# Hybrid retention, mLSTM and S5 block with split-precision feed-forward

A Trainium2 kernel in Tile, and a series of changes to it. Each change is traced through the code, then its result is given.

The kernel computes one block for 512 tokens of width 2048, with features on partitions and tokens along the free dimension. Weight blocks other than those of `w_down` stream from `wall` through `wblk`, which splits each into F32R high and low parts, and `mm3` sums three TensorE products in a PSUM bank. Twelve retention and mLSTM heads and the S5 steps are interleaved with the projections through `at` and `tick`. In the feed-forward, `up` makes four squared-relu tiles per trip, `forms` builds seven combinations, and `down` multiplies them with quarters of `w_down` in a Winograd scheme that `gather` sums into `accs`. Semaphores and slots follow from tracked reads and writes of tiles, and PSUM is divided by `PB` into eight banks under four tags.

## The inputs

The reference program's inputs, by name, type and shape:

~~~text
x: float32 [1, 512, 2048]
p: float32 [1, 1, 512, 256]
positions: int32 [1, 512]
w_in: float32 [1, 2048, 6668]
mlstm_conv_w: float32 [1, 4, 1536]
mlstm_conv_b: float32 [1, 1536]
mlstm_i_bias: float32 [1, 6]
mlstm_f_bias: float32 [1, 6]
ret_norm_w: float32 [1, 768]
mlstm_norm_w: float32 [1, 768]
s5_lambda_re: float32 [1, 32, 64]
s5_lambda_im: float32 [1, 32, 64]
s5_log_dt: float32 [1, 32]
s5_B_re: float32 [1, 32, 64, 16]
s5_B_im: float32 [1, 32, 64, 16]
s5_C_re: float32 [1, 32, 16, 64]
s5_C_im: float32 [1, 32, 16, 64]
s5_D: float32 [1, 512]
s5_glu_w: float32 [1, 512, 512]
s5_glu_b: float32 [1, 512]
w_out: float32 [1, 2048, 2048]
ln1_w: float32 [1, 2048]
ln1_b: float32 [1, 2048]
w_up: float32 [1, 2048, 8192]
w_down: float32 [1, 8192, 2048]
w_gate: float32 [1, 2048, 2048]
w_ple: float32 [1, 256, 2048]
ln2_w: float32 [1, 2048]
ln2_b: float32 [1, 2048]
~~~

## The kernel

This version passes the check below. Parts that the changes do not touch are left out, as marked.

~~~python
from contextlib import ExitStack, nullcontext
import numpy as np
import concourse.bass as bass
import concourse.tile as tile
from concourse import mybir
from concourse._compat import with_exitstack
F32 = mybir.dt.float32
F32R = mybir.dt.float32r
I32 = mybir.dt.int32
AF = mybir.ActivationFunctionType
ALU = mybir.AluOpType
MUL, ADD, SUB, MAX, MIN = ALU.mult, ALU.add, ALU.subtract, ALU.max, ALU.min
PSUM = bass.MemoryType.PSUM
DRAM = bass.MemoryType.DRAM
D = 2048
S = 512
KT = D // 128
HD = 128
NH = 6
C = 128
NC = S // C
FF = 4 * D
FT = FF // 128
SW = 512
NS = 16
EPS = 1e-5
ALPHA = 2.0 ** 0.25
MAGIC = 12582912.0
INV2PI = 0.15915494309189535
def _cut(v, bits=12):
    m, e = np.frexp(v)
    return float(np.ldexp(np.round(m * 2.0 ** bits), e - bits))
# ... lines 33 to 38 left out
TWOPI = 6.283185
NB = 68
AT = (1, 3, 3, 5, 5, 7, 7, 9, 11, 15)
AT_LAST = (1, 3, 3, 5, 5, 6, 7, 7, 8, 10)
GF = 4
S5_AT = [int(20 + 4.6 * s) for s in range(NS)]
V_CONV, V_GB, V_RN, V_MN, V_LRE, V_LIM, V_LDT, V_SD, V_GLB = 0, 60, 61, 67, 73, 89, 105, 121, 125
V_LN1W, V_LN1B, V_LN2W, V_LN2B, NV = 129, 145, 161, 177, 193
K_MASK, K_DEC, K_QD, K_KD, K_IOTA, K_INVF, K_ID, NK = 0, 128, 896, 1664, 1670, 1738, 1740, 1868
def _pack(w, m, kb):
    k, n = w.shape
    return w.reshape(k // (kb * 128), kb, 128, n // (m * 128), m * 128).transpose(3, 0, 2, 1, 4).reshape(-1, 128, kb * m * 128)
ORDER = [x for h in range(NH) for x in (h, NH + h)][:-1] + [12, 13, 14, 15, 11]
W_SU = 0
W_GATE = W_SU + 8
W_HEAD = W_GATE + 2
W_GLU = W_HEAD + 12 * 4 * 2
W_OUT = W_GLU + 2
W_PLE = W_OUT + 32
W_UP = W_PLE + 4
W_DOWN = W_UP + 128
W_G = W_DOWN + 128
NW = W_G + 32
@with_exitstack
def hybrid_block_kernel(ctx: ExitStack, tc: tile.TileContext, xT, pT, pos, wall, vec, cst, s5b, s5c, out):
    nc = tc.nc
    V, A, G, P = nc.vector, nc.scalar, nc.gpsimd, nc.tensor
    def pool(name, bufs=1, **kw):
        return ctx.enter_context(tc.tile_pool(name=name, bufs=bufs, **kw))
# ... lines 68 to 74 left out
    PB = dict(mm=2, bu=2, ya=1, wk=3)
    def bank(tag):
        return pp.tile([128, S], F32, tag=tag, bufs=PB[tag], name=tag)
    def abuf(name):
        return act.tile([128, S], F32R, tag="a", name=name)
    def stt(out, in0, scalar, in1, op0, op1, e=None, tmp=None):
        if e is G:
            t = out if tmp is None else tmp
            ts(t, in0, scalar, None, op0, e=G)
            tt(out, t, in1, op1, G)
        else:
            V.scalar_tensor_tensor(out=out, in0=in0, scalar=scalar, in1=in1, op0=op0, op1=op1)
    def tt(out, a, b, op, e=None):
        (e or V).tensor_tensor(out=out, in0=a, in1=b, op=op)
    def ts(out, a, s1, s2, op0, op1=None, e=None):
        if op1 is None:
            (e or V).tensor_scalar(out=out, in0=a, scalar1=s1, scalar2=None, op0=op0)
        else:
            (e or V).tensor_scalar(out=out, in0=a, scalar1=s1, scalar2=s2, op0=op0, op1=op1)
    def acp(out, in_, scale=1.0):
        return A.activation(out=out, in_=in_, func=AF.Copy, scale=scale)
    def split(x, hi, lo):
        acp(hi, x)
        pools["dve"] = V.tensor_tensor(out=lo, in0=x, in1=hi, op=SUB).ins
    def wblk(i, parts=1):
        with tc.high_priority(2000):
            raw = wrp.tile([128, 1024], F32, tag="raw", name="raw")
            wh = whp.tile([128, 1024], F32R, tag="wh", name="wh")
            wl = wlp.tile([128, 1024], F32R, tag="wl", name="wl")
            for p in range(parts):
                sl = slice(p * 1024 // parts, (p + 1) * 1024 // parts)
                nc.sync.dma_start(out=raw[:, sl], in_=wall[i][:, sl])
                split(raw[:, sl], wh[:, sl], wl[:, sl])
        return wh, wl
    def mm3(ps, wh, wl, xh, xl, start, stop):
        P.matmul(out=ps, lhsT=wh, rhs=xh, start=start, stop=False)
        P.matmul(out=ps, lhsT=wh, rhs=xl, start=False, stop=False)
        pools["pe"] = P.matmul(out=ps, lhsT=wl, rhs=xh, start=False, stop=stop).ins
# ... lines 113 to 115 left out
    def at(t, f):
        steps.setdefault(t, []).append(f)
    def tick():
        for f in steps.pop(now[0], []):
            f()
        now[0] += 1
    def gemm(i, banks, acts, m, kb, n=None, sl=slice(0, S)):
        n = n or KT
        for b in range(n // kb):
            if i == W_SU:
                xload(2 * b)
            wh, wl = wblk(i + b, 2 if i + b == W_SU else 1)
            if i == W_SU:
                xload(2 * b + 1)
            js, qs = range(m), range(kb)
            for j, q in [(j, q) for j in js for q in qs] if n == kb else [(j, q) for q in qs for j in js]:
                k, w = b * kb + q, slice((q * m + j) * 128, (q * m + j + 1) * 128)
                xh, xl = (a[:, sl] for a in acts[k])
                mm3(banks[j], wh[:, w], wl[:, w], xh, xl, k == 0, k == n - 1)
            tick()
    hpi = cp.tile([128, 1], F32, name="hpi")
    V.memset(hpi, 1.5707963)
    warm = cp.tile([128, 1], F32, name="warm")
    acp(warm, hpi)
    vv = cp.tile([128, NV], F32, name="vv")
    ident = cp.tile([128, 128], F32, name="ident")
    nmean = cp.tile([128, S], F32, name="nmean")
    xs = []
    right, xpool = ExitStack(), ExitStack()
    hp = right.enter_context(tc.tile_pool(name="heads", bufs=1, side="right"))
    xp = xpool.enter_context(tc.tile_pool(name="xr", bufs=5, side="right"))
    def xload(k):
        with tc.high_priority(2000):
            xr = xp.tile([128, S], F32, tag="xr", name="xr")
            nc.sync.dma_start(out=xr, in_=xT[k])
            xh, xl = abuf(f"xh{k}"), abuf(f"xl{k}")
            split(xr, xh, xl)
            xs.append((xh, xl))
    ydr = dr.tile([KT, 128, S], F32, name="ydr")
    udr = dr.tile([4, 2, 128, S], F32R, name="udr")
    rows = dr.tile([NH, 2, NC, C], F32, name="rows")
    pldr = dr.tile([KT, 128, S], F32, name="pldr")
    x1dr = dr.tile([KT, 128, S], F32, name="x1dr")
    def rsqrt(pl, v, n):
        r = pl.tile([128, n], F32, tag="rs_r", name="rs_r")
        u = pl.tile([128, n], F32, tag="rs_u", name="rs_u")
        ui, ri = u.bitcast(I32), r.bitcast(I32)
        ts(ui, v.bitcast(I32), 1, None, ALU.logical_shift_right)
        ts(ri, ui, -1, 0x5F3759DF, MUL, ADD)
        for _ in range(3):
            stt(u, r, -0.5, r, MUL, MUL)
            tt(u, u, v, MUL)
            stt(r, u, 1.5, r, ADD, MUL)
        return r
    def turns(pl, ang, shape, pre, e):
        def T(n, dt=F32):
            return pl.tile(shape, dt, name=pre + n)
        ah = T("ah", F32R)
        al, p, f, g = T("al"), T("p"), T("f"), T("g")
        def frac(src, c, dst):
            ts(p, src, c, None, MUL, e=e)
            ts(dst, p, MAGIC, None, ADD, e=e)
            ts(dst, dst, MAGIC, None, SUB, e=e)
            tt(dst, p, dst, SUB, e)
# ... lines 180 to 194 left out
    def sincos(pl, v, w, outs, shape, pre):
        s = pl.tile(shape, F32, name=pre + "s")
# ... lines 197 to 208 left out
    def apool(name, bufs=1, **kw):
        return pha.enter_context(tc.tile_pool(name=name, bufs=bufs, **kw))
    ac = apool("aconst")
    kk = ac.tile([128, K_ID], F32, name="kk")
    cosr = ac.tile([128, S], F32, name="cosr")
    sinr = ac.tile([128, S], F32, name="sinr")
    bre = ac.tile([128, NS, 32], F32, name="bre")
    bim = ac.tile([128, NS, 32], F32, name="bim")
    mag = ac.tile([128, NS], F32, name="mag")
    bs = ac.tile([128, NS, NB], F32, name="bs")
    bc = ac.tile([128, NS, NB], F32, name="bc")
    nsn = ac.tile([128, NS, 3], F32, name="nsn")
    cvw = ac.tile([128, 60], F32, name="cvw")
    hw = ac.tile([128, 12], F32, name="hw")
    RT = ac.tile([128, 3, 128], F32, name="RT")
    setx = ExitStack()
    sp = setx.enter_context(tc.tile_pool(name="set", bufs=1))
    def T(n, shape=(128, NS), dt=F32):
        return sp.tile(list(shape), dt, name="z" + n)
    H = S // 2
    pi = sp.tile([128, H], I32, name="pi")
# ... lines 230 to 233 left out
    def consts():
        nc.sync.dma_start(out=vv, in_=vec)
        for i in range(2):
            nc.sync.dma_start(out=pi[64 * i:64 * i + 64], in_=pos[i * H:(i + 1) * H].partition_broadcast(64))
        nc.sync.dma_start(out=kk, in_=cst[:, :K_ID])
        nc.sync.dma_start(out=ident, in_=cst[:, K_ID:K_ID + 128])
        nc.sync.dma_start(out=Bs, in_=s5b)
    def rotary_tables():
        pf = sp.tile([128, H], F32, name="pf")
# ... lines 243 to 278 left out
    def small():
        a = T("a0")
        tt(rden, lre, lre, MUL)
        tt(a, lim, lim, MUL)
        tt(rden, rden, a, ADD)
        V.reciprocal(out=rden, in_=rden)
        ts(cvw[:, :30], vv[:, V_CONV:V_CONV + 30], 0.5, None, MUL)
        ts(cvw[:, 30:], vv[:, V_CONV + 30:V_CONV + 60], 0.5 * HD ** -0.5, None, MUL)
        ts(hw, vv[:, V_RN:V_RN + 12], 0.5, None, MUL)
# ... lines 288 to 323 left out
    for f, (th, tl) in enumerate((("kT", "qT"), ("dm", "qd"), ("sT", "on"), ("ktok", "vt"))):
        uh = hp.tile([128, S], F32R, tag=th, bufs=1, name="uh")
        ul = hp.tile([128, S], F32R, tag=tl, bufs=1, name="ul")
# ... lines 327 to 374 left out
    def gate_columns():
        rp = bank("wk")
        for i, r in enumerate((g, e, t)):
            P.transpose(rp[:, i * C:(i + 1) * C], r, ident)
        acp(RT.rearrange("p k c -> p (k c)"), rp[:, :3 * C])
    at(14, gate_columns)
    def ht(tag, shape=(128, S), dt=F32, bufs=1):
        return hp.tile(list(shape), dt, tag=tag, bufs=bufs, name=tag)
    def zt(tag, shape=(128, S), dt=F32, bufs=1):
        return pools["s5"].tile(list(shape), dt, tag=tag, bufs=bufs, name=tag)
    def ch(ap):
        return ap.rearrange("p (c t) -> p c t", c=NC)
    gl = []
    ybank = {}
    def s5_tile(s, t0):
# ... lines 390 to 416 left out
        def inputs():
            tp = bank("wk")
            for j in range(2):
                P.transpose(tp[:, 128 * j:128 * j + 128], q["st"][:, j].rearrange("p a b -> p (a b)"), ident)
            q["bt"] = zt("bt", (128, 256), F32R)
            acp(q["bt"], tp[:, :256])
# ... lines 423 to 452 left out
        def outputs():
# ... lines 454 to 461 left out
            if s % 2 == 1:
                if s % 4 == 1:
                    ybank["y"] = zt("yt")
                r = slice(32 * (s % 4) - 32, 32 * (s % 4) + 32)
                y = ybank["y"][r]
                V.tensor_copy(out=y, in_=yb[0:64])
# ... lines 468 to 475 left out
    def s5_out(f, y):
# ... lines 477 to 488 left out
        gh, gl_ = zt(f"gh{f}", dt=F32R), zt(f"gl{f}", dt=F32R)
        split(y, gh, gl_)
        gl.append((gh, gl_))
    def glu():
        for p in range(2):
            gb_ = [bank("mm"), bank("mm")]
            gemm(W_GLU + p, gb_, gl, 2, 4, 4)
            for j in range(2):
                f = 2 * p + j
# ... lines 498 to 504 left out
                ts(y, y, 0.25, None, MUL)
                nc.sync.dma_start(out=ydr[12 + f], in_=y)
    def tmajor(src, name):
        tp = bank("wk")
        for c in range(NC):
            P.transpose(tp[:, c * C:(c + 1) * C], src[:, c * C:(c + 1) * C], ident)
        return tp
    def rotary(ps, name):
        a, b = ht("ta"), ht("tb")
        with tc.high_priority(200):
            acp(b[0:64], ps[64:128])
            acp(b[64:128], ps[0:64])
            tt(a, ps, cosr, MUL)
        tt(b, b, sinr, MUL)
        r = ht(name)
        tt(r, a, b, ADD)
        return r
    def scores(kT, qT):
        sc = bank("wk")
        for c in range(NC):
            cs = slice(c * C, (c + 1) * C)
            P.matmul(out=sc[:, cs], lhsT=kT[:, cs], rhs=qT[:, cs], start=True, stop=True)
        return sc
    def norm_stats(src):
        bn = ht("bn", (128, NC, 6))
        ag = ht("ag", (128, NC, 2))
        for c in range(NC):
            V.bn_stats(out=bn[:, c], in_=src[c])
        for c in range(NC):
            V.bn_aggr(out=ag[:, c], in_=bn[:, c])
        return ag[:, :, 0], ag[:, :, 1]
    def normed(src, mu, sc):
        nb = ht("nb", (128, NC))
        stt(nb, mu, -1.0, sc, MUL, MUL)
        o = ht("on", (128, NC, C))
        for c in range(NC):
            A.activation(out=o[:, c], in_=src[c], func=AF.Identity, scale=sc[:, c:c + 1], bias=nb[:, c:c + 1])
        return o
    def normed_T(o):
        tp = bank("wk")
        for c in range(NC):
            P.transpose(tp[:, c * C:(c + 1) * C], o[:, c], ident)
        return tp
    def finish(i, y):
        if i == 11:
            yh, yl = abuf("yh"), abuf("yl")
            split(y, yh, yl)
            ys.append((yh, yl))
        else:
            nc.sync.dma_start(out=ydr[i], in_=y)
    def head(w, ts_, fs):
        b = []
        t0 = now[0]
        for t, f in zip(ts_, fs):
            at(t0 + t, lambda f=f: f(b))
        for j in range(4):
            b.append(bank("mm"))
            gemm(w + 2 * j, [b[j]], xs, 1, 8)
    def v_rows(q):
        tp = tmajor(q["vs"], "v")
        vt = q["vt"] = ht("vt", (128, NC, C + 1))
        acp(vt[:, :, :C], ch(tp))
    def ret_head(h, w):
        cd = float(np.float32(np.exp(np.log(1.0 - 2.0 ** (-5.0 - h)) * C)))
        q = {}
        def k0(b):
            q["k"] = rotary(b[0], "kT")
        def k1(b):
            tp = tmajor(q["k"], "k")
            q["kd"] = ht("ktok", (128, NC, C))
            acp(q["kd"].rearrange("p c t -> p (c t)"), tp, kk[:, K_KD + h:K_KD + h + 1])
        def q0(b):
            q["q"] = rotary(b[1], "qT")
        def q1(b):
            sc = scores(q["k"], q["q"])
            q["s"] = ht("sT", (128, NC, C))
            dec = kk[:, K_DEC + h * C:K_DEC + (h + 1) * C].unsqueeze(1).to_broadcast([128, NC, C])
            tt(q["s"], ch(sc), dec, MUL)
            q["qd"] = ht("qd", (128, NC, C))
            qdc = kk[:, K_QD + h * C:K_QD + (h + 1) * C].unsqueeze(1).to_broadcast([128, NC, C])
            tt(q["qd"], ch(q["q"]), qdc, MUL)
        def v0(b):
            q["vs"] = ht("ta")
            acp(q["vs"], b[2])
        def v1(b):
            v_rows(q)
        def g0(b):
            t = ht("ta")
            g = q["g"] = ht("tg")
            A.activation(out=t, in_=b[3], func=AF.Tanh, scale=0.5)
            stt(g, t, 1.0, b[3], ADD, MUL)
        def kv(b):
            vt = q["vt"]
            kv = bank("wk")
            St = q["St"] = ht("St", (128, NC - 1, C + 1))
            for c in range(NC - 1):
                P.matmul(out=kv[:, c * C:(c + 1) * C], lhsT=q["kd"][:, c], rhs=vt[:, c, :C], start=True, stop=True)
            V.tensor_copy(out=St[:, 0, :C], in_=kv[:, 0:C])
            for c in range(1, NC - 1):
                stt(St[:, c, :C], St[:, c - 1, :C], cd, kv[:, c * C:(c + 1) * C], MUL, ADD)
        def o0(b):
            ob = bank("wk")
            vt, St = q["vt"], q["St"]
            for c in range(NC):
                cs = slice(c * C, (c + 1) * C)
                P.matmul(out=ob[:, cs], lhsT=q["s"][:, c], rhs=vt[:, c, :C], start=True, stop=(c == 0))
                if c:
                    P.matmul(out=ob[:, cs], lhsT=q["qd"][:, c], rhs=St[:, c - 1, :C], start=False, stop=True)
            src = [ob[:, c * C:(c + 1) * C] for c in range(NC)]
            mu, var = norm_stats(src)
            ve = ht("ve", (128, NC))
            ts(ve, var, EPS, None, ADD)
            q["o"] = normed(src, mu, rsqrt(hp, ve, NC))
        def o1(b):
            y = ht("y")
            stt(y, normed_T(q["o"]), hw[:, h:h + 1], q["g"], MUL, MUL)
            finish(h, y)
        head(w, AT, (k0, k1, q0, q1, v0, v1, g0, kv, o0, o1))
    def conv_silu(ps, j, name):
        a, t = ht("ta"), ht("tb")
        w_ = cvw[:, 5 * j:5 * j + 5]
        with tc.high_priority(200):
            A.activation(out=a, in_=ps, func=AF.Identity, scale=w_[:, 3:4], bias=w_[:, 4:5])
            for d in (1, 2, 3):
                stt(a[:, d:], ps[:, :S - d], w_[:, 3 - d:4 - d], a[:, d:], MUL, ADD)
        A.activation(out=t, in_=a, func=AF.Tanh, scale=1.0 if j < NH else HD ** 0.5)
        r = ht(name)
        stt(r, t, 1.0, a, ADD, MUL)
        return r
    def ml_head(h, w):
        q = {}
        def row(b):
            q["mb"], q["wb"] = ht("mb"), ht("wb")
            for i, t in enumerate((q["mb"], q["wb"])):
                nc.sync.dma_start(out=t, in_=rows[h, i].rearrange("c t -> (c t)").partition_broadcast(128))
        def k0(b):
            q["k"] = conv_silu(b[0], NH + h, "kT")
        def k1(b):
            tp = tmajor(q["k"], "k")
            q["kw"] = ht("ktok", (128, NC, C))
            for c in range(NC):
                acp(q["kw"][:, c], tp[:, c * C:(c + 1) * C], RT[:, 1, 32 * c + h:32 * c + h + 1])
            dm = q["dm"] = ht("dm", (128, NC, C))
            tt(dm, ch(q["mb"]), kk[:, K_MASK:K_MASK + C].unsqueeze(1).to_broadcast([128, NC, C]), ADD)
            for c in range(NC):
                A.activation(out=dm[:, c], in_=dm[:, c], func=AF.Exp, bias=RT[:, 0, 32 * c + h:32 * c + h + 1])
        def q0(b):
            q["q"] = conv_silu(b[1], h, "qT")
        def q1(b):
            sc = scores(q["k"], q["q"])
            q["s"] = ht("sT", (128, NC, C))
            tt(q["s"], ch(sc), q["dm"], MUL)
            q["qd"] = ht("qd", (128, NC, C))
            tt(q["qd"], ch(q["q"]), ch(q["wb"]), MUL)
        def v0(b):
            q["vs"] = ht("ta")
            acp(q["vs"], b[2])
        def v1(b):
            v_rows(q)
            V.memset(q["vt"][:, :, C:C + 1], 1.0)
        def g0(b):
            q["g"] = ht("tg")
            A.activation(out=q["g"], in_=b[3], func=AF.Tanh, scale=0.5)
        def kv(b):
            vt, wb = q["vt"], q["wb"]
            kv = bank("wk")
            St = q["St"] = ht("St", (128, NC - 1, C + 1))
            for c in range(NC - 1):
                P.matmul(out=kv[:, c * 129:(c + 1) * 129], lhsT=q["kw"][:, c], rhs=vt[:, c], start=True, stop=True)
            V.tensor_copy(out=St[:, 0], in_=kv[:, 0:129])
            for c in range(1, NC - 1):
                stt(St[:, c], St[:, c - 1], wb[:, (c + 1) * C - 1:(c + 1) * C], kv[:, c * 129:(c + 1) * 129], MUL, ADD)
        def o0(b):
            obs = [bank("wk"), bank("wk")]
            vt, St = q["vt"], q["St"]
            for c in range(NC):
                o = obs[c // 2][:, (c % 2) * 129:(c % 2) * 129 + 129]
                P.matmul(out=o, lhsT=q["s"][:, c], rhs=vt[:, c], start=True, stop=(c == 0))
                if c:
                    P.matmul(out=o, lhsT=q["qd"][:, c], rhs=St[:, c - 1], start=False, stop=True)
            src = [obs[c // 2][:, (c % 2) * 129:(c % 2) * 129 + C] for c in range(NC)]
            mu, var = norm_stats(src)
            dn, ve = ht("dn", (128, NC)), ht("ve", (128, NC))
            for i in range(2):
# ... lines 689 to 696 left out
            tt(rs, rs, dn, MUL)
            q["o"] = normed(src, mu, rs)
        def o1(b):
            y, y2 = ht("tb"), ht("y")
            acp(y, normed_T(q["o"]), hw[:, NH + h:NH + h + 1])
            stt(y2, q["g"], 1.0, y, ADD, MUL)
            finish(NH + h, y2)
        at(now[0], lambda: row(None))
        head(w, AT if h < NH - 1 else AT_LAST, (k0, k1, q0, q1, v0, v1, g0, kv, o0, o1))
    ys = []
    for s in range(NS):
        s5_tile(s, S5_AT[s])
    for i in range(12):
        if i == 11:
            glu()
        (ret_head, ml_head)[i % 2](i // 2, W_HEAD + 8 * i)
    pha.close()
    bp = pool("bconst")
    stage = ExitStack()
    def spool(name, bufs=1, **kw):
        return stage.enter_context(tc.tile_pool(name=name, bufs=bufs, **kw))
    accp = spool("acc", KT)
    rp_ = spool("tmp", 2)
    onec = bp.tile([128, 1], F32, name="onec")
    V.memset(onec, 1.0)
    sd = bp.tile([128, S], F32, name="sd")
    sq = accp.tile([128, S], F32, tag="sq", bufs=1, name="sq")
    def tmp(tag, dt=F32, bufs=2):
        return rp_.tile([128, S], dt, tag=tag, bufs=bufs, name=tag)
    def col_mean(src, name, c0=0, c1=NC):
        ps = bank("wk")
        n = c1 - c0
        for c in range(n):
            P.matmul(out=ps[:, c:c + 1], lhsT=src[:, (c0 + c) * C:(c0 + c + 1) * C], rhs=onec, start=True, stop=True)
        m = bp.tile([128, n], F32, tag=name, name=name)
        ts(m, ps[:, :n], 1.0 / D, None, MUL)
        return m
    def row_bcast(col, ps, n):
        for c in range(n):
            P.matmul(out=ps[:, c * C:(c + 1) * C], lhsT=col[:, c:c + 1].to_broadcast([128, 128]), rhs=ident, start=True, stop=True)
    def ln_coeffs(c0=0, c1=NC):
        n = c1 - c0
        mu, m2 = col_mean(sd, "mu", c0, c1), col_mean(sq, "m2", c0, c1)
        t = bp.tile([128, n], F32, tag="lt", name="lt")
        tt(t, mu, mu, MUL)
        stt(t, m2, EPS, t, ADD, SUB)
        rs = rsqrt(bp, t, n)
        stt(t, mu, -1.0, rs, MUL, MUL)
        a, b = bank("wk"), bank("wk")
        row_bcast(rs, a, n)
        row_bcast(t, b, n)
        return a[:, :n * C], b[:, :n * C]
    def ln_apply(z, ab, k, w, b):
        t = tmp("q")[:, :z.shape[1]]
        A.activation(out=t, in_=ab[1], func=AF.Identity, scale=vv[:, w + k:w + k + 1], bias=vv[:, b + k:b + k + 1])
        tt(z, z, ab[0], MUL)
        stt(z, z, vv[:, w + k:w + k + 1], t, MUL, ADD)
    def accumulate(d, first, sl=slice(0, S)):
        q = tmp("q")[:, sl]
        A.activation(out=q, in_=d, func=AF.Square)
        if first:
            V.tensor_copy(out=sd[:, sl], in_=d)
            V.tensor_copy(out=sq[:, sl], in_=q)
        else:
            tt(sd[:, sl], sd[:, sl], d, ADD)
            tt(sq[:, sl], sq[:, sl], q, ADD)
    for i in ORDER[:-1]:
        yr = tmp("r", bufs=3)
        nc.sync.dma_start(out=yr, in_=ydr[i])
        yh, yl = abuf("yh"), abuf("yl")
        split(yr, yh, yl)
        ys.append((yh, yl))
    acc = []
    for gidx in range(8):
        tag = ("mm", "bu")[gidx % 2]
        b = [bank(tag), bank(tag)]
        gemm(W_OUT + gidx * 4, b, ys, 2, 4, KT)
        for j in range(2):
            k = 2 * gidx + j
            xr = tmp("xr")
            nc.scalar.dma_start(out=xr, in_=xT[k])
            z = accp.tile([128, S], F32, tag="acc", name="acc")
            t = tmp("t")
            stt(t, xr, ALPHA, nmean, MUL, ADD)
            with tc.high_priority(200):
                tt(z, t, b[j], ADD)
            acc.append(z)
            accumulate(z, k == 0)
        if gidx == 0:
# ... lines 786 to 788 left out
    for k in range(2):
        xr = tmp("xr")
        nc.scalar.dma_start(out=xr, in_=pT[k])
        ph, pl_ = (hfp.tile([128, S], F32R, tag="h" + n, name="p" + n) for n in "hl")
        split(xr, ph, pl_)
        pls.append((ph, pl_))
    ab = ln_coeffs()
    with tc.issue_after(pools["pe"]):
        for gidx in range(4):
            b = [bank("mm"), bank("mm"), bank("bu"), bank("bu")]
            gemm(W_PLE + gidx, b, pls, 4, 2, 2)
            for j in range(4):
                t = tmp("t")
                acp(t, b[j], 0.5)
                nc.scalar.dma_start(out=pldr[4 * gidx + j], in_=t)
    x1 = []
    for k in range(KT):
        z = acc[k]
        ln_apply(z, ab, k, V_LN1W, V_LN1B)
        xh, xl = abuf("x1h"), abuf("x1l")
        split(z, xh, xl)
        x1.append((xh, xl))
        nc.sync.dma_start(out=x1dr[k], in_=z)
    stage.close()
    ffp = spool("ff")
    accs = {}
    def up(c, g, hs):
        b = [bank("mm"), bank("mm")]
        for i in range(4):
            wh, wl = wblk(W_UP + (2 * c + g) * 4 + i)
            for q in range(4):
                for j in range(2):
                    k, w = 4 * i + q, slice((2 * q + j) * 128, (2 * q + j + 1) * 128)
                    mm3(b[j], wh[:, w], wl[:, w], *x1[k], k == 0, k == KT - 1)
            if i < 3:
                yield
        for j in range(2):
            r = ffp.tile([128, S], F32, tag="r", bufs=4, name="r")
            with tc.high_priority(400):
                A.activation(out=r, in_=b[j], func=AF.Relu)
                A.activation(out=r, in_=r, func=AF.Square)
            hs.append(r)
        yield
    T2 = S // 2
    A11, A12, A22, S1, S2, S3, S4 = range(7)
    def forms(a, b):
        fh = ffp.tile([128, 7 * T2], F32R, tag="fh", bufs=2, name="fh")
        fl = ffp.tile([128, 7 * T2], F32R, tag="fl", bufs=2, name="fl")
        s = ffp.tile([128, 4 * T2], F32, tag="fs", bufs=1, name="fs")
        p = [s[:, i * T2:(i + 1) * T2] for i in range(4)]
        tt(p[0], a[:, T2:], b[:, T2:], ADD)
        tt(p[1], p[0], a[:, :T2], SUB)
        tt(p[2], a[:, :T2], a[:, T2:], SUB)
        tt(p[3], b[:, :T2], p[1], SUB)
        split(a[:, :T2], fh[:, :T2], fl[:, :T2])
        split(b, fh[:, T2:3 * T2], fl[:, T2:3 * T2])
        split(s, fh[:, 3 * T2:], fl[:, 3 * T2:])
        return fh, fl
    def down(c, p, fs):
        i = W_DOWN + (2 * c + p) * 4
        with tc.high_priority(2000):
            raw = []
            for j in range(4):
                t = ffp.tile([128, 1024], F32, tag="raw", bufs=4, name="rawd")
                nc.sync.dma_start(out=t, in_=wall[i + j])
                raw.append(t)
        b11, b12, b22, b21 = raw
        def product(form, src, banks, first):
            with tc.high_priority(2000):
                wh = whp.tile([128, 1024], F32R, tag="wh", name="wh")
                wl = wlp.tile([128, 1024], F32R, tag="wl", name="wl")
                split(src, wh, wl)
            for t in range(2):
                o = slice(form * T2 + t * C, form * T2 + (t + 1) * C)
                for q in range(2):
                    w = slice(q * S, (q + 1) * S)
                    (fh, fl), st = fs[q], first and q == 0
                    for x, y in ((fh, wh), (fh, wl), (fl, wh)):
                        P.matmul(out=banks[t], lhsT=x[:, o], rhs=y[:, w], start=st, stop=x is fl and q == 1, skip_group_check=not first)
                        st = False
        def gather(name, banks):
            for t in range(2):
                with tc.high_priority(400):
                    if (p, name, t) not in accs:
                        z = accs[p, name, t] = ffp.tile([128, S], F32, tag="acc", bufs=20, name="acc")
                        V.tensor_copy(out=z, in_=banks[t])
                    else:
                        z = accs[p, name, t]
                        tt(z, z, banks[t], ADD)
        def less(dst, x, y):
            with tc.high_priority(2000):
                tt(dst, x, y, SUB)
        ba = [bank("bu"), bank("bu")]
        product(A11, b11, ba, True)
        gather("p1", ba)
        yield
        less(b12, b12, b11)
        bc_ = [bank("wk"), bank("wk")]
        product(S1, b12, bc_, True)
        gather("c22", bc_)
        yield
        less(b12, b22, b12)
        bb = [bank("ya"), bank("wk")]
        product(S2, b12, bb, True)
        gather("c12", bb)
        yield
        product(A12, b21, ba, False)
        gather("c11", ba)
        yield
        less(b11, b12, b11)
        product(S3, b11, bb, False)
        gather("c22", bb)
        yield
        product(S4, b22, bc_, False)
        gather("c12", bc_)
        yield
        less(b21, b21, b12)
        product(A22, b21, bb, False)
        gather("c21", bb)
        yield
    rr = []
    def result(p):
        for n in ("c12", "c21", "c22"):
            for t in range(2):
                tt(accs[p, n, t], accs[p, n, t], accs[p, "p1", t], ADD)
        for j in range(8):
            k = 8 * p + j
            xr = ffp.tile([128, S], F32, tag="r", bufs=4, name="x1r")
            nc.sync.dma_start(out=xr, in_=x1dr[k])
            tp = bank("mm")
            for t in range(NC):
                src = accs[p, f"c{t // 2 + 1}{j // 4 + 1}", t % 2]
                P.transpose(tp[:, t * C:(t + 1) * C], src[:, (j % 4) * C:(j % 4 + 1) * C], ident)
            z = ffp.tile([128, S], F32, tag="r", bufs=4, name="z")
            stt(z, xr, ALPHA, tp, MUL, ADD)
            xh, xl = abuf("rh"), abuf("rl")
            split(z, xh, xl)
            rr.append((xh, xl))
            if k == 0:
                V.tensor_copy(out=sd, in_=z)
            else:
                tt(sd, sd, z, ADD)
    NF = FT // 4
    hs = []
    for g in range(2):
        for _ in up(0, g, hs):
            pass
    for c in range(NF):
        fs = [forms(hs[2 * q], hs[2 * q + 1]) for q in range(2)]
        nx = []
        for p in range(2):
            d, u = down(c, p, fs), up(c + 1, p, nx) if c + 1 < NF else iter(())
            for i, _ in enumerate(d):
                if i % 2 == 0:
                    next(u, None)
        hs = nx
    result(0)
    result(1)
    stage.close()
    accp = spool("acc2", KT)
    rp_ = spool("tmp2", 2)
    acc = [accp.tile([128, S], F32, tag="acc", name="acc") for _ in range(KT)]
    sq = accp.tile([128, S], F32, tag="sq", bufs=1, name="sq")
    mx = col_mean(sd, "mu")
    ts(mx, mx, -1.0, None, MUL)
    mb = bank("wk")
    row_bcast(mx, mb, NC)
    acp(nmean, mb)
    def gate(g, sl):
        tag = ("mm", "bu")[g % 2]
        b = [bank(tag)[:, sl], bank(tag)[:, sl]]
        gemm(W_G + g * 4, b, rr, 2, 4, sl=sl)
        for j in range(2):
            k = 2 * g + j
            z = acc[k][:, sl]
            pt, t = tmp("xr")[:, sl], tmp("t")[:, sl]
            nc.scalar.dma_start(out=pt, in_=pldr[k][:, sl])
            stt(z, rr[k][0][:, sl], 1.0, nmean[:, sl], MUL, ADD)
            tt(z, z, rr[k][1][:, sl], ADD)
            with tc.high_priority(200):
                A.activation(out=t, in_=b[j], func=AF.Tanh, scale=0.5)
            stt(t, t, 1.0, pt, ADD, MUL)
            tt(z, z, t, ADD)
            accumulate(z, k == 0, sl)
    for g in range(GF):
        gate(g, slice(0, S))
    for i in range(2):
        sl = slice(i * S // 2, (i + 1) * S // 2)
        for g in range(GF, 8):
            gate(g, sl)
        for k in range(2, KT, 3):
            z = acc[k][:, sl]
            acp(z, z, vv[:, V_LN2W + k:V_LN2W + k + 1])
        ab = ln_coeffs(2 * i, 2 * i + 2)
        As = tmp("r", bufs=3)[:, sl]
        acp(As, ab[0])
        for k in range(KT):
            z = acc[k][:, sl]
            if k % 3 == 2:
                t = tmp("xr")[:, sl]
                A.activation(out=t, in_=ab[1], func=AF.Identity, scale=vv[:, V_LN2W + k:V_LN2W + k + 1], bias=vv[:, V_LN2B + k:V_LN2B + k + 1])
                tt(z, z, As, MUL, G)
                tt(z, z, t, ADD, G)
            else:
                ln_apply(z, ab, k, V_LN2W, V_LN2B)
            nc.sync.dma_start(out=out[k][:, sl], in_=z)
    stage.close()
def prep(i):
    f = np.float32
    i = {k: np.asarray(v) for k, v in i.items()}
    xT = np.ascontiguousarray(i["x"][0].T.reshape(KT, 128, S))
    pT = np.ascontiguousarray(i["p"][0, 0].T.reshape(2, 128, S))
    w = i["w_in"][0]
    R = NH * HD
    gates = np.zeros((D, 128), f)
    gates[:, 0:6] = w[:, 8 * R:8 * R + 6]
    gates[:, 32:38] = w[:, 8 * R + 6:8 * R + 12]
    gates[:, 64:] = 1.0
    blocks = [_pack(w[:, 8 * R + 12:], 4, 2), _pack(gates, 1, 8)]
    for h in range(NH):
        for base in (0, 4 * R):
            for part in (1, 0, 2, 3):
                o = base + part * R + h * HD
                blocks.append(_pack(w[:, o:o + HD], 1, 8))
    w_out = i["w_out"][0].reshape(KT, 128, D)[ORDER].reshape(D, D)
    blocks += [_pack(i["s5_glu_w"][0], 2, 4), _pack(w_out, 2, 4), _pack(i["w_ple"][0], 4, 2),
               _pack(i["w_up"][0], 2, 4)]
    wd = i["w_down"][0].reshape(FT // 4, 2, 2, 128, 2, 2, 512).transpose(0, 4, 2, 5, 3, 1, 6)
    wd = wd.reshape(FT // 4, 2, 4, 128, 1024)[:, :, [0, 1, 3, 2]]
    blocks.append(wd.reshape(-1, 128, 1024))
    blocks.append(_pack(i["w_gate"][0], 2, 4))
    wall = np.concatenate(blocks, 0)
    def cols(a):
        return np.asarray(a).reshape(-1, 128).T
    vec = np.zeros((128, NV), f)
    cw, cb = i["mlstm_conv_w"][0], i["mlstm_conv_b"][0]
    cv = np.concatenate([cw, cb[None]], 0).reshape(5, 12, 128).transpose(2, 1, 0)
    vec[:, V_CONV:V_CONV + 60] = cv.reshape(128, 60)
    vec[0:6, V_GB] = i["mlstm_i_bias"][0]
    vec[32:38, V_GB] = i["mlstm_f_bias"][0]
    vec[:, V_RN:V_RN + 6] = cols(i["ret_norm_w"][0])
    vec[:, V_MN:V_MN + 6] = cols(i["mlstm_norm_w"][0])
    vec[:, V_LRE:V_LRE + NS] = cols(i["s5_lambda_re"][0])
    vec[:, V_LIM:V_LIM + NS] = cols(i["s5_lambda_im"][0])
    vec[:, V_LDT:V_LDT + NS] = cols(np.repeat(i["s5_log_dt"][0], 64))
    vec[:, V_SD:V_SD + 4] = cols(i["s5_D"][0])
    vec[:, V_GLB:V_GLB + 4] = cols(i["s5_glu_b"][0])
    for o, n in ((V_LN1W, "ln1_w"), (V_LN1B, "ln1_b"), (V_LN2W, "ln2_w"), (V_LN2B, "ln2_b")):
        vec[:, o:o + KT] = cols(i[n][0])
    s5b = np.zeros((128, 2, NS, 32), f)
    s5c = np.zeros((NS, 128, 2, 64), f)
    for j, n in enumerate(("s5_B_re", "s5_B_im")):
        b = i[n][0].reshape(NS, 2, 64, 16)
        for g in range(2):
            s5b[64 * g:64 * g + 64, j, :, 16 * g:16 * g + 16] = b[:, g].transpose(1, 0, 2)
    for j, n in enumerate(("s5_C_re", "s5_C_im")):
        c = i[n][0].reshape(NS, 2, 16, 64)
        for s in range(NS):
            for g in range(2):
# ... lines 1048 to 1062 left out
    cst[:, K_INVF] = np.concatenate([inv, inv])
    return dict(xT=xT, pT=pT, pos=i["positions"].reshape(S), wall=wall, vec=vec, cst=cst, s5b=s5b, s5c=s5c)
def kernel(**inputs):
    import concourse.bacc as _bacc
    from concourse.bass_utils import run_bass_kernel_spmd as _run
    nc = _bacc.Bacc("TRN2", target_bir_lowering=False, num_devices=1)
    arrays, args = {}, []
    for name, a in prep(inputs).items():
        arrays[f"in_{name}_dram"] = a
        args.append(nc.dram_tensor(f"in_{name}_dram", a.shape, mybir.dt.from_np(a.dtype), kind="ExternalInput").ap())
    args.append(nc.dram_tensor("out_0_dram", (KT, 128, S), F32, kind="ExternalOutput").ap())
# ... lines 1074 to 1076 left out
    got = r.results[0]["out_0_dram"]
    return np.ascontiguousarray(np.asarray(got).reshape(D, S).T).reshape(1, S, D)
~~~

## The check

Each version is built for the chip and then run in the instruction-level simulator with its race detector on. The run must end, and the outputs must be finite and agree with the reference within bounds. A version can fail by a data race (a PSUM bank conflict among them), a semaphore race, a deadlock, NaN or inf, wrong values, a read of memory that it has not written, or a refusal by the build. The simulator fills memory that was never written with NaN and refuses most reads of bytes that still belong to an earlier tile. Tile gives a tile its slot at its first write; tiles of one tag take their slots in the order in which the code first writes them, while other ready work may be reordered; a deadlock over slots is found when the kernel is built.

## Change 1, to the kernel above

~~~diff
--- before.py
+++ after.py
@@ -1012,10 +1012,9 @@
                 blocks.append(_pack(w[:, o:o + HD], 1, 8))
     w_out = i["w_out"][0].reshape(KT, 128, D)[ORDER].reshape(D, D)
     blocks += [_pack(i["s5_glu_w"][0], 2, 4), _pack(w_out, 2, 4), _pack(i["w_ple"][0], 4, 2),
-               _pack(i["w_up"][0], 2, 4)]
-    wd = i["w_down"][0].reshape(FT // 4, 2, 2, 128, 2, 2, 512).transpose(0, 4, 2, 5, 3, 1, 6)
-    wd = wd.reshape(FT // 4, 2, 4, 128, 1024)[:, :, [0, 1, 3, 2]]
-    blocks.append(wd.reshape(-1, 128, 1024))
+               _pack(i["w_up"][0], 4, 2)]
+    wd = i["w_down"][0]
+    blocks += [_pack(wd[c * 512:(c + 1) * 512], 2, 4) for c in range(FT // 4)]
     blocks.append(_pack(i["w_gate"][0], 2, 4))
     wall = np.concatenate(blocks, 0)
     def cols(a):
~~~

The change repacks `w_up` on the host with `_pack(..., 4, 2)` and lays out `w_down` as `_pack(..., 2, 4)` blocks of 512 rows, leaving the device code as it is. Two things are to be checked: whether each slice `(2 * q + j) * 128` that `up` takes matches `x1[4 * i + q]` and `b[j]`, and whether the four blocks `down` loads are the quarters `b11, b12, b22, b21`.

`_pack(w, m, kb)` puts `kb` row tiles by `m` column tiles in a block, with tile (q, j) at column `(q * m + j) * 128`. Packed with 4 and 2, `w_up` gives 16 column groups of 8 blocks, so block `W_UP + (2 * c + g) * 4 + i` is group c, row pair 4g + i. `up` still slices `(2 * q + j) * 128`. For c = g = i = 0, q = 1, j = 0 the slice starts at 256, where the host put row tile 0 and column tile 2. The device multiplies it with `x1[1]` and adds it into `b[0]`.

For `down`, a new block holds 256 columns of all four row tiles. `product` reads `w = slice(q * S, (q + 1) * S)` as 512 columns of one row tile, but finds 256 columns of row tile 2q followed by 256 of 2q + 1. For p = 0, `less(b12, b12, b11)` subtracts columns 0–255 from 256–511, which are no quarters. Both arrays still give 128 blocks, so every load stays in bounds and the sums are wrong.

Verdict: it gives wrong values.

Result: the version gave wrong values.

~~~text
output 0 (1, 512, 2048): relative error 1.192e+00 (under 2e-2 is asked for); farthest at (0, 399, 1390): 30.13054656982422 for -27.42422103881836
~~~

## Change 2, to the kernel above

~~~diff
--- before.py
+++ after.py
@@ -812,23 +812,17 @@
     stage.close()
     ffp = spool("ff")
     accs = {}
-    def up(c, g, hs):
+    def up(c, g):
         b = [bank("mm"), bank("mm")]
-        for i in range(4):
-            wh, wl = wblk(W_UP + (2 * c + g) * 4 + i)
-            for q in range(4):
-                for j in range(2):
-                    k, w = 4 * i + q, slice((2 * q + j) * 128, (2 * q + j + 1) * 128)
-                    mm3(b[j], wh[:, w], wl[:, w], *x1[k], k == 0, k == KT - 1)
-            if i < 3:
-                yield
+        gemm(W_UP + (2 * c + g) * 4, b, x1, 2, 4)
+        hs = []
         for j in range(2):
             r = ffp.tile([128, S], F32, tag="r", bufs=4, name="r")
             with tc.high_priority(400):
                 A.activation(out=r, in_=b[j], func=AF.Relu)
                 A.activation(out=r, in_=r, func=AF.Square)
             hs.append(r)
-        yield
+        return hs
     T2 = S // 2
     A11, A12, A22, S1, S2, S3, S4 = range(7)
     def forms(a, b):
@@ -853,7 +847,7 @@
                 nc.sync.dma_start(out=t, in_=wall[i + j])
                 raw.append(t)
         b11, b12, b22, b21 = raw
-        def product(form, src, banks, first):
+        def product(form, src, banks, first, last):
             with tc.high_priority(2000):
                 wh = whp.tile([128, 1024], F32R, tag="wh", name="wh")
                 wl = wlp.tile([128, 1024], F32R, tag="wl", name="wl")
@@ -879,33 +873,26 @@
             with tc.high_priority(2000):
                 tt(dst, x, y, SUB)
         ba = [bank("bu"), bank("bu")]
-        product(A11, b11, ba, True)
+        product(A11, b11, ba, True, False)
         gather("p1", ba)
-        yield
         less(b12, b12, b11)
         bc_ = [bank("wk"), bank("wk")]
-        product(S1, b12, bc_, True)
+        product(S1, b12, bc_, True, False)
         gather("c22", bc_)
-        yield
         less(b12, b22, b12)
         bb = [bank("ya"), bank("wk")]
-        product(S2, b12, bb, True)
+        product(S2, b12, bb, True, False)
         gather("c12", bb)
-        yield
-        product(A12, b21, ba, False)
+        product(A12, b21, ba, False, True)
         gather("c11", ba)
-        yield
         less(b11, b12, b11)
-        product(S3, b11, bb, False)
+        product(S3, b11, bb, False, False)
         gather("c22", bb)
-        yield
-        product(S4, b22, bc_, False)
+        product(S4, b22, bc_, False, True)
         gather("c12", bc_)
-        yield
         less(b21, b21, b12)
-        product(A22, b21, bb, False)
+        product(A22, b21, bb, False, True)
         gather("c21", bb)
-        yield
     rr = []
     def result(p):
         for n in ("c12", "c21", "c22"):
@@ -929,18 +916,14 @@
             else:
                 tt(sd, sd, z, ADD)
     NF = FT // 4
-    hs = []
-    for g in range(2):
-        for _ in up(0, g, hs):
-            pass
+    hs = up(0, 0) + up(0, 1)
     for c in range(NF):
         fs = [forms(hs[2 * q], hs[2 * q + 1]) for q in range(2)]
         nx = []
         for p in range(2):
-            d, u = down(c, p, fs), up(c + 1, p, nx) if c + 1 < NF else iter(())
-            for i, _ in enumerate(d):
-                if i % 2 == 0:
-                    next(u, None)
+            if c + 1 < NF:
+                nx += up(c + 1, p)
+            down(c, p, fs)
         hs = nx
     result(0)
     result(1)
~~~

The change turns `up` and `down` from generators into plain functions, runs `up(c + 1, p)` through `gemm` before `down(c, p, fs)`, and gives `product` a `last` parameter. Two things are to be checked: whether `gemm` pairs each weight slice with the `x1[k]` and bank that the old loop used, and whether the four `r` slots are released by `forms` before `up(c + 1, p)` needs them.

`gemm(W_UP + (2 * c + g) * 4, b, x1, 2, 4)` has n = 16 and kb = 4, so it loads four blocks, and none is `W_SU`. As n differs from kb, q runs outside and j inside, with `k = b * kb + q` and a slice at `(q * m + j) * 128`, where m = 2. That is `x1[4 * i + q]` into `b[j]`, started at k = 0 and stopped at k = 15, exactly the old pairing.

`up(0, 0) + up(0, 1)` fills the four `r` slots. In trip c both `forms` calls stand before `up(c + 1, p)` and contain every later read of the `hs` tiles. They wait for `fh` and `fl` slots, whose last readers are in `down(c - 1, 1)`, earlier still. Each `up(c + 1, p)` therefore takes two released slots, and no circle arises.

`product` never reads `last`: `stop=x is fl and q == 1` closes each group before `gather` reads it. `up` holds 2 `mm` banks while `down` holds 2 `bu`, 3 `wk` and 1 `ya`, which is what `PB` grants.

Verdict: it passes the check.

Result: the version passed the check.

## Change 3, to the kernel above

~~~diff
--- before.py
+++ after.py
@@ -719,6 +719,8 @@
     rp_ = spool("tmp", 2)
     onec = bp.tile([128, 1], F32, name="onec")
     V.memset(onec, 1.0)
+    minus = bp.tile([128, 128], F32R, name="minus")
+    V.memset(minus.bitcast(F32), -1.0 / D)
     sd = bp.tile([128, S], F32, name="sd")
     sq = accp.tile([128, S], F32, tag="sq", bufs=1, name="sq")
     def tmp(tag, dt=F32, bufs=2):
@@ -881,6 +883,10 @@
         ba = [bank("bu"), bank("bu")]
         product(A11, b11, ba, True)
         gather("p1", ba)
+        if c == NF - 1:
+            for n in ("c12", "c21", "c22"):
+                for t in range(2):
+                    tt(accs[p, n, t], accs[p, n, t], accs[p, "p1", t], ADD)
         yield
         less(b12, b12, b11)
         bc_ = [bank("wk"), bank("wk")]
@@ -907,27 +913,18 @@
         gather("c21", bb)
         yield
     rr = []
-    def result(p):
-        for n in ("c12", "c21", "c22"):
-            for t in range(2):
-                tt(accs[p, n, t], accs[p, n, t], accs[p, "p1", t], ADD)
-        for j in range(8):
-            k = 8 * p + j
-            xr = ffp.tile([128, S], F32, tag="r", bufs=4, name="x1r")
-            nc.sync.dma_start(out=xr, in_=x1dr[k])
-            tp = bank("mm")
-            for t in range(NC):
-                src = accs[p, f"c{t // 2 + 1}{j // 4 + 1}", t % 2]
-                P.transpose(tp[:, t * C:(t + 1) * C], src[:, (j % 4) * C:(j % 4 + 1) * C], ident)
-            z = ffp.tile([128, S], F32, tag="r", bufs=4, name="z")
-            stt(z, xr, ALPHA, tp, MUL, ADD)
-            xh, xl = abuf("rh"), abuf("rl")
-            split(z, xh, xl)
-            rr.append((xh, xl))
-            if k == 0:
-                V.tensor_copy(out=sd, in_=z)
-            else:
-                tt(sd, sd, z, ADD)
+    def result(k):
+        p, j = k // 8, k % 8
+        z = ffp.tile([128, S], F32, tag="r", bufs=4, name="z")
+        nc.sync.dma_start(out=z, in_=x1dr[k])
+        tp = bank("mm")
+        for t in range(NC):
+            src = accs[p, f"c{t // 2 + 1}{j // 4 + 1}", t % 2]
+            P.transpose(tp[:, t * C:(t + 1) * C], src[:, (j % 4) * C:(j % 4 + 1) * C], ident)
+        stt(z, z, ALPHA, tp, MUL, ADD)
+        xh, xl = abuf("rh"), abuf("rl")
+        split(z, xh, xl)
+        rr.append((xh, xl))
     NF = FT // 4
     hs = []
     for g in range(2):
@@ -938,33 +935,52 @@
         nx = []
         for p in range(2):
             d, u = down(c, p, fs), up(c + 1, p, nx) if c + 1 < NF else iter(())
-            for i, _ in enumerate(d):
+            for i in range(7):
                 if i % 2 == 0:
                     next(u, None)
+                next(d)
+                if c == NF - 1 and p == 1:
+                    for k in ((0,), (1,), (2,), (3,), (4,), (5,), (6, 7))[i]:
+                        result(k)
+            next(d, None)
         hs = nx
-    result(0)
-    result(1)
+    gb = {0: [bank("bu"), bank("bu")], 1: [bank("wk"), bank("wk")], 2: [bank("ya"), bank("wk")]}
+    def gate_blocks(g, b, i0, i1, sl):
+        for i in range(i0, i1):
+            wh, wl = wblk(W_G + g * 4 + i)
+            for q in range(4):
+                for j in range(2):
+                    k, w = 4 * i + q, slice((2 * q + j) * 128, (2 * q + j + 1) * 128)
+                    xh, xl = (a[:, sl] for a in rr[k])
+                    mm3(b[j], wh[:, w], wl[:, w], xh, xl, k == 0, k == KT - 1)
+    full = slice(0, S)
+    for g in gb:
+        gate_blocks(g, gb[g], 0, 2, full)
+        for k in range(8 + 3 * g, min(11 + 3 * g, KT)):
+            result(k)
+    mb = bank("mm")
+    for k in range(KT):
+        P.matmul(out=mb, lhsT=minus, rhs=rr[k][0], start=k == 0, stop=k == KT - 1)
+    acp(nmean, mb)
     stage.close()
     accp = spool("acc2", KT)
     rp_ = spool("tmp2", 2)
     acc = [accp.tile([128, S], F32, tag="acc", name="acc") for _ in range(KT)]
     sq = accp.tile([128, S], F32, tag="sq", bufs=1, name="sq")
-    mx = col_mean(sd, "mu")
-    ts(mx, mx, -1.0, None, MUL)
-    mb = bank("wk")
-    row_bcast(mx, mb, NC)
-    acp(nmean, mb)
     def gate(g, sl):
-        tag = ("mm", "bu")[g % 2]
-        b = [bank(tag)[:, sl], bank(tag)[:, sl]]
-        gemm(W_G + g * 4, b, rr, 2, 4, sl=sl)
+        if g in gb:
+            b = gb[g]
+            gate_blocks(g, b, 2, 4, sl)
+        else:
+            tag = ("bu", "mm")[g % 2]
+            b = [bank(tag)[:, sl], bank(tag)[:, sl]]
+            gate_blocks(g, b, 0, 4, sl)
         for j in range(2):
             k = 2 * g + j
             z = acc[k][:, sl]
             pt, t = tmp("xr")[:, sl], tmp("t")[:, sl]
             nc.scalar.dma_start(out=pt, in_=pldr[k][:, sl])
-            stt(z, rr[k][0][:, sl], 1.0, nmean[:, sl], MUL, ADD)
-            tt(z, z, rr[k][1][:, sl], ADD)
+            tt(z, z, nmean[:, sl], ADD)
             with tc.high_priority(200):
                 A.activation(out=t, in_=b[j], func=AF.Tanh, scale=0.5)
             stt(t, t, 1.0, pt, ADD, MUL)
~~~

The change spreads `result` over the last `down` and the first gate blocks, starts three gate groups early in `gb`, computes `nmean` by matmuls with `minus`, and reduces the start of `z` in `gate` to one add of `nmean`. Two things are to be checked: whether the `gb` banks keep their partial sums until `gate` finishes them, and whether `acc[k]` holds the residual when `tt(z, z, nmean[:, sl], ADD)` reads it.

`gb` takes two `bu`, three `wk` and one `ya` bank, all that `PB` grants those tags. Until `gate_blocks(g, b, 2, 4, sl)` closes a group, the other banks written are `tp`, `mb` and those of group 3, all under `mm`. Each bank tile is [128, 512] F32, a whole 2 KiB bank, and the Trainium skill's page "PSUM — Partial Sum Buffer" says a first matmul clears written-bits only in its own bank. Start is at k = 0 and stop at k = 15, so the six partial sums survive.

`stage.close()` frees `ff`, where `result` held its `r` tiles `z`, and `accp = spool("acc2", KT)` is opened over that space. The `acc` list only calls `accp.tile`; nothing copies `rr[k]` into it. In `gate(0, ...)` the first instruction on `acc[0]` is `tt(z, z, nmean[:, sl], ADD)`, which reads the tile it is about to write. Those bytes still belong to an earlier `z` of `result`, and the read is refused. A chip would add leftovers in place of the residual.

Verdict: it reads memory that it has not written, or goes out of bounds.

Result: the version read memory that it had not written, or went out of bounds.

~~~text
RuntimeError: Attempt to read data for sbuf tensor acc_17669 (id: 2543) accessed memory that's potentially conflicting with
  - z_17536 (line 918, id: 2525)
~~~

## Change 4, to the kernel above

~~~diff
--- before.py
+++ after.py
@@ -963,8 +963,7 @@
             z = acc[k][:, sl]
             pt, t = tmp("xr")[:, sl], tmp("t")[:, sl]
             nc.scalar.dma_start(out=pt, in_=pldr[k][:, sl])
-            stt(z, rr[k][0][:, sl], 1.0, nmean[:, sl], MUL, ADD)
-            tt(z, z, rr[k][1][:, sl], ADD)
+            tt(z, z, nmean[:, sl], ADD)
             with tc.high_priority(200):
                 A.activation(out=t, in_=b[j], func=AF.Tanh, scale=0.5)
             stt(t, t, 1.0, pt, ADD, MUL)
~~~

The change replaces the two instructions in `gate` that build `z` from `rr[k][0]`, `nmean` and `rr[k][1]` with a single in-place add of `nmean` to `z`. Two things are to be checked: whether `acc[k]` holds the residual `rr[k]` over `sl` before that add reads it, and whether `nmean` holds the negated column mean of that residual by then.

`stage.close()` frees the pool `ff`, and `accp = spool("acc2", KT)` is opened over that space. The `acc` list calls `accp.tile` 16 times and writes nothing, and a tile gets its slot at its first write. The residual `z` of `result` was split into `xh` and `xl` and survives only as `rr[k]`, in `abuf` tiles. In `gate(0, slice(0, S))` with j = 0, the first instruction on `acc[0]` is `tt(z, z, nmean[:, sl], ADD)`, with one tile as input and output. It reads before anything has written, and the bytes are those of `ff`, where `result` loaded `x1dr[k]` into the `r` tile named "x1r".

`nmean` is in order: `result` sums all 16 `z` tiles in `sd`, `col_mean` multiplies by `1.0 / D`, `ts(mx, mx, -1.0, None, MUL)` negates, and `row_bcast` with `acp(nmean, mb)` spreads the rows before any `gate`. That does not supply the missing residual. The simulator refuses the add's read of `acc[0]`, and a chip would sum stale feed-forward data.

Verdict: it reads memory that it has not written, or goes out of bounds.

Result: the version read memory that it had not written, or went out of bounds.

~~~text
RuntimeError: Attempt to read data for sbuf tensor acc_17495 (id: 2540) accessed memory that's potentially conflicting with
  - x1r_17460 (line 916, id: 2532)
~~~
